# A change to a kernel

A Trainium2 kernel in raw Bass. Each change is traced through the code before it is run; then its result is given, and at the end why.

## The inputs

From the reference program:

~~~python
D_MODEL = 1024
BATCH = 1
SEQ = 256
DEPTH = 1
HEAD_DIM = 64
NSA_HEADS = 8
NSA_KV_HEADS = 2
NSA_GROUP = NSA_HEADS // NSA_KV_HEADS
SB_HEADS = 8
CMP_BLOCK = 32
CMP_STRIDE = 16
CMP_HIDDEN = HEAD_DIM
SEL_BLOCK = 64
SEL_TOPK = 16
WINDOW = 512
NSA_QBLOCK = 64
SB_QBLOCK = 128
N_BUCKETS = 32
MAX_DISTANCE = 128
D_FF = 4 * D_MODEL
EPS = 1e-6
FORCED_BONUS = 1e4
NEG_BLOCK = -1e9
NEG_LOGIT = -1e30
Q_A_W = NSA_HEADS * HEAD_DIM
KV_A_W = NSA_KV_HEADS * HEAD_DIM
GATE_A_W = NSA_HEADS * 3
SB_W = SB_HEADS * HEAD_DIM
IN_SPLITS = (Q_A_W, KV_A_W, KV_A_W, KV_A_W, KV_A_W, KV_A_W, KV_A_W, GATE_A_W, SB_W, SB_W, SB_W, D_MODEL, D_MODEL)
IN_WIDTH = Q_A_W + 6 * KV_A_W + GATE_A_W + 3 * SB_W + 2 * D_MODEL
MEM_LEN = 256
CHUNK = 128
SG_GROUPS = 8
SG_GROUP_DIM = 64
SG_WIDTH = SG_GROUPS * SG_GROUP_DIM
MLA_HEADS = 8
MLA_NOPE = 64
MLA_ROPE = 32
MLA_V = 64
MLA_QK = MLA_NOPE + MLA_ROPE
MLA_Q_RANK = 384
MLA_KV_RANK = 256
MLA_WIDTH = MLA_HEADS * MLA_V
MEM_HEADS = 4
COL_U = 0
def setup_inputs(seed=0):
    out = dict(first_inputs(seed))
    for name, value in second_inputs(seed + 1).items():
        if name != "x":
            out[name + "_2"] = value
    return out
def setup_inputs(seed=0):
    import zlib
    import numpy as np
    out = dict(_drawn_inputs(seed))
    spreads = {}
    factors = {'rel_bias': 3.27,
     'norm1_g': 8.0,
     'norm2_g': 5.325,
     'cmp_k_w1': 3.374,
     'cmp_k_w2': 3.211,
     'q_norm_g': 8.0,
     'k_norm_g': 8.0,
     'ffn1_norm_2': 2.901,
     'mix_norm_2': 2.846,
     'b_gate_2': 21.573,
     'sg_ln_g_2': 39.058,
     'sg_ln_b_2': 64.0,
     'mla_cq_norm_2': 8.0,
     'mla_ckv_norm_2': 8.0,
     'mla_q_norm_2': 8.0,
     'mla_k_norm_2': 8.0,
     'mem_norm_2': 8.0,
     'mem_q_norm_2': 8.0,
     'mem_k_norm_2': 8.0,
     'ffn2_norm_2': 10.623,
     'sg_b_2': 6.536}
    for name, (base, spread) in spreads.items():
        noise = np.random.default_rng([zlib.crc32(name.encode()), seed]).standard_normal(out[name].shape)
        drawn = base * np.exp(spread * noise) if base else spread * noise
        out[name] = __import__('jax').numpy.asarray(drawn.astype(out[name].dtype))
    for name, factor in factors.items():
        out[name] = (out[name] * factor).astype(out[name].dtype)
    return out
~~~

## The kernel

This version passes the check below. Parts that the changes do not touch are left out, as marked.

~~~python
from contextlib import ExitStack
import numpy as np
import concourse.bass as bass
from concourse import mybir
F32 = mybir.dt.float32
F32R = mybir.dt.float32r
I32 = mybir.dt.int32
ACT = mybir.ActivationFunctionType
ALU = mybir.AluOpType
AX = mybir.AxisListType
P = 128
T = 256
TT = T // P
D = 1024
KD = D // P
HD = 64
DFF, DFF2 = 4096, 2816
KF, KF2 = DFF // P, DFF2 // P
# ... lines 19 to 24 left out
SLOT = 8
# ... lines 26 to 31 left out
SQ = 3
RING = 6
HALVES = 4
# ... lines 35 to 49 left out
def span(first, n=P):
# ... lines 51 to 58 left out
def stream_chunks():
# ... lines 60 to 67 left out
    full = [span(k * P) for k in range(KD)]
# ... lines 69 to 153 left out
def shape_constants():
# ... lines 155 to 191 left out
    return m, buckets, {"angle": angle, "phase": phase, "sees_a_block": sees, "eps": np.full((1, P), EPS)}
# ... lines 193 to 204 left out
def proj_names():
# ... lines 206 to 216 left out
    def swiglu(p):
        return [f"{p}{w}{m}" for m in range(KF2) for w in "gu"] + [f"{p}d{m}" for m in range(KD)]
    out += swiglu("f1")
    out += [f"cq{b}" for b in range(3)] + [f"ckv{b}" for b in range(2)] + ["kr"] + [f"qm{b}" for b in range(4)]
# ... lines 221 to 251 left out
def long_names():
    out = [f"sbo{b}" for b in range(4)] + [f"nsao{b}" for b in range(4)] + ["x1_ss", "x2_ss", "x3_ss"]
    out += [f"mlao{b}" for b in range(4)] + [f"memo{b}" for b in range(4)] + ["x4_ss"]
    return out
ROW_X, ROW_MEM, ROW_1, ROW_2, ROW_3, ROW_4 = range(6)
def build(nc, stream, ada, x_t, mem_t, cols_d, mats_d, buckets_d, table_d, pos_d, cmp_w2_d,
# ... lines 258 to 260 left out
    with ExitStack() as ctx:
        def sb(name, shape, dt=F32):
            return ctx.enter_context(nc.sbuf_tensor(name, shape, dt))
        def sem(name):
            return ctx.enter_context(nc.semaphore(name))
        psum = [ctx.enter_context(nc.psum_tensor(f"bank{b}", [P, 512], F32)) for b in range(8)]
        rounded_view = {}
        def sb_split(name, shape):
            first = -(-nc.sbuf_base // 32) * 32
            t = sb(name, shape)
            rounded_view[t.name] = nc.alloc_sbuf_tensor_at(name + "_rounded", shape, F32R, offset=first)
            return t
        def R(ap):
            return bass.AP(rounded_view[ap.tensor.name], ap.offset, ap.ap)
        def both(hi, lo):
            assert hi.tensor.name == lo.tensor.name and lo.offset == hi.offset + T
# ... lines 277 to 282 left out
        rounded = sb_split("rounded", [P, HALVES * SLOT * P])
        ada_ring = sb("ada_ring", [P, ADA_RING, D])
        ada_acc = sb_split("ada_acc", [P, 2, D])
        mod = sb("mod", [P, 48])
        mats = sb_split("mats", [P, len(MATRICES), P])
        ident_rounded = sb("ident_rounded", [P, P], F32R)
        cols = sb("cols", [P, N_COLS])
        half_bias = sb("half_bias", [P, 24])
        c_act = sb("c_act", [P, 2, 8])
        half_column = sb("half_column", [P, 1])
        x = sb("x", [P, KD, T])
        u_both = sb_split("u", [P, 2 * KD, T])
        u, u_lo = u_both[:, 0::2, :], u_both[:, 1::2, :]
# ... lines 296 to 301 stand in the diff
        attn_a, attn_b = shared[:, 24:28, :], shared[:, 28:32, :]
        attn_c = bias[:, 0:4, :]
        k_squares = bias[:, 4:8, :]
        mem_hi, mem_lo = shared[:, 4:12, :], bias
        attn_a_lo1, attn_b_lo1 = pair_k[:, 0:4, :], pair_q[:, 4:8, :]
        attn_a_lo2, attn_c_lo2 = pair_q[:, 0:4, :], bias[:, 4:8, :]
        cmp_sb = attn_a[0:CMP_ROWS, 0, :].rearrange("p (w c) -> p w c", w=2)
        cmp_w2 = attn_a[:, 1, :].rearrange("p (w c) -> p w c", w=2)
        gates, merged = wide[:, 0:24, :], wide[:, 24:32, :]
        merged_lo1, merged_lo2 = wide[:, 16:24, :], pair_k
        mem_n, mem_squares, mem_n_lo = wide[:, 0:8, :], wide[:, 8:16, :], wide[:, 24:32, :]
        squares = sb("squares", [P, SQ, T])
        log_ms = sb("log_ms", [P, T])
        rinv = sb("rinv", [P, 2, T])
        row_rinv = sb("row_rinv", [P, T])
# ... lines 317 to 338 left out
        latent = ada_flat[:, 0:1280].rearrange("p (b t) -> p b t", t=T)
# ... lines 340 to 348 left out
        row_squares = turned[:, :, :, :].rearrange("p a b c -> p (a b c)").rearrange("p (k t) -> p k t", t=T)
        pos_i = sb("pos_i", [P, T], I32)
        rope_n = row_squares[:, 0:4, :]
# ... lines 352 to 361 left out
        slot_full = [sem(f"slot_full{i}") for i in range(RING)]
        slot_used, slot_rounded, slot_split = sem("slot_used"), sem("slot_rounded"), sem("slot_split")
        slot_split_by_pool = sem("slot_split_by_pool")
        ada_full = [sem(f"ada_full{i}") for i in range(ADA_RING)]
        ada_early_full = {(j, k): sem(f"ada_early_full{j}{k}") for j in range(2) for k in range(KD)}
        ada_used, scale_summed = sem("ada_used"), sem("scale_summed")
        bank_full = [sem(f"bank_full{b}") for b in range(8)]
        bank_free = [sem(f"bank_free{b}") for b in range(8)]
        loaded = {n: sem(f"loaded_{n}") for n in ("x", "x_end", "mem", "mem_end", "mem_back", "cols", "mats", "bias_in", "small", "pos", "sg", "bias")}
        mem_stored, mem_summed = sem("mem_stored"), sem("mem_summed")
        c_spread_ready, shift_ready, ident_loaded = sem("c_spread_ready"), sem("shift_ready"), sem("ident_loaded")
        bias_stored, bias_cmp_filled = sem("bias_stored"), sem("bias_cmp_filled")
        stored = sem("stored")
# ... lines 375 to 380 stand in the diff
        u_normed, u_rounded, u_ready = sem("u_normed"), sem("u_rounded"), sem("u_ready")
        mod_ready, half_bias_ready = sem("mod_ready"), sem("half_bias_ready")
        gate_t_ready, tanh_ready = sem("gate_t_ready"), sem("tanh_ready")
        cmp_tanh_ready, cmp_rinv_ready, cmp_k_ready = sem("cmp_tanh_ready"), sem("cmp_rinv_ready"), sem("cmp_k_ready")
        sb_log_ready, softplus_ready, sb_logits_ready = sem("sb_log_ready"), sem("softplus_ready"), sem("sb_logits_ready")
        logits_ready, weights_raw, weights_ready = sem("logits_ready"), sem("weights_raw"), sem("weights_ready")
        merged_raw, merged_rounded, merged_ready = sem("merged_raw"), sem("merged_rounded"), sem("merged_ready")
        silu_ready = sem("silu_ready")
        gate_scaled, half_copied = sem("gate_scaled"), sem("half_copied")
        def gated_before(before):
            return 0 if before == KF else KF2 - 1
        def halves_before(before):
            return KF - W1_WIDE + (0 if before == KF else 2 * KF2 - 1)
        mask_rounded = sem("mask_rounded")
        lines_cleared = sem("lines_cleared")
        hidden_raw, hidden_rounded, hidden_ready = sem("hidden_raw"), sem("hidden_rounded"), sem("hidden_ready")
        latent_ready, k_pe_ready = sem("latent_ready"), sem("k_pe_ready")
        rope_angle_ready, rope_ready = sem("rope_angle_ready"), sem("rope_ready")
        sg_var_ready, sg_dev_ready, sg_ln_ready = sem("sg_var_ready"), sem("sg_dev_ready"), sem("sg_ln_ready")
        sg_ready = sem("sg_ready")
        branches_added = sem("branches_added")
        gelu_ready, raw_gate_ready = sem("gelu_ready"), sem("raw_gate_ready")
        ones_ready = sem("ones_ready")
        act_step, dve_step = sem("act_step"), sem("dve_step")
        def full(eng, name):
            b, k = where[name]
            eng.wait_ge(bank_full[b], k + 1)
# ... lines 408 to 418 left out
        def gathered_blocks(row):
            return KD - 3 if row in (ROW_1, ROW_3) else KD - 1
# ... lines 421 to 425 left out
        def slot_round(q):
            return rounded[:, q % HALVES * SLOT * P:(q % HALVES + 1) * SLOT * P]
        def splitter(split):
            at = {"next": 0}
            def ahead(name, reach=HALVES):
                while at["next"] < len(split_slots) and split_slots[at["next"]] < slot_at[name] + reach:
                    split(at["next"], split_slots[at["next"]])
                    at["next"] += 1
            return ahead
        def bank(name):
            return psum[where[name][0]]
        def free(ins, name):
            ins.then_inc(bank_free[where[name][0]], 1)
        def mat(name):
            return mats[:, MAT[name], :]
        def col(name, i=0, rows=slice(0, P)):
            return cols[rows, AT[name] + i:AT[name] + i + 1]
        def chain(eng, s):
            n = [0]
            def step(ins):
                n[0] += 1
                ins.then_inc(s, 1)
                eng.wait_ge(s, n[0])
            return step
        def backwards(ap, last, n, by=1):
            (step, rows), *middle, (inner, _) = ap.ap
            return bass.AP(ap.tensor, ap.offset + last * inner, [[step, rows], *middle, [-by * inner, n]])
# ... lines 453 to 457 left out
        def _(sp):
# ... lines 459 to 482 left out
            full(sp, "ada0b")
# ... lines 484 to 498 left out
        def _(pe):
            at = {"chunk": 0, "owed": 0, "squares": 0}
# ... lines 501 to 518 left out
            def take(n=1):
                c = at["chunk"]
                slot, first = c // SLOT, c % SLOT * P
                if first == 0:
# ... lines 523 to 525 left out
                return (R(slot_round(nth_split[slot])[:, first:first + n * P]),
                        R(slot_weights(slot)[:, first:first + n * P]))
# ... lines 528 to 532 left out
            def project(name, k, rhs, ready=None):
                ps = claim(name)
                hi, lo = rhs
                for i in range(k):
                    chunk = at["chunk"]
                    w_hi, w_lo = take()
                    if ready:
                        ready(i)
                    give_back(mm(ps[:, 0:T], w_hi, R(hi[:, i, :]), i == 0), chunk)
                    mm(ps[:, 0:T], w_hi, R(lo[:, i, :]))
                    ins = mm(ps[:, 0:T], w_lo, R(hi[:, i, :]), stop=i == k - 1)
                done(ins, name)
            def project_wide(name, k, rhs, ready=None):
                ps = claim(name)
                hi, lo = rhs
                for i in range(k):
                    chunk = at["chunk"]
                    w_hi, w_lo = take()
                    if ready:
                        ready(i)
# ... lines 553 to 572 stand in the diff
                ps = [claim(n) for n in names]
                hi, lo = lhs
                for i in range(k):
                    if halfway and i == k // 2:
                        halfway()
                    chunk = at["chunk"]
                    w_hi, w_lo = take(width // P)
                    if ready:
                        ready(i)
                    for t in range(TT):
                        at_t = slice(t * P, (t + 1) * P)
# ... lines 584 to 587 left out
                        ins = mm(ps[t][:, 0:width], R(lo[:, i, at_t]), w_hi, stop=i == k - 1)
                        if i == k - 1:
                            done(ins, names[t])
            def sum_squares(name, matrix, n=1):
                ps = claim("ss_" + name)
                for i in range(n):
                    q = at["squares"]
                    at["squares"] += 1
                    pe.wait_ge(squares_ready, q + 1)
                    ins = mm(ps[:, 0:T], mat(matrix), squares[:, q % SQ, :], i == 0, i == n - 1)
                done(ins, "ss_" + name)
            def sum_gathered(name, row):
                ps = claim(name)
                pe.wait_ge(row_gathered, row - ROW_1 + 1)
                n = gathered_blocks(row)
                mm(ps[:, 0:T], mat("ones"), row_squares[:, n - 1, :], True)
                for i in range(n, KD):
                    pe.wait_ge(row_squares_ready, row * KD + i + 1)
                    ins = mm(ps[:, 0:T], mat("ones"), row_squares[:, i, :], stop=i == KD - 1)
                done(ins, name)
            def sum_row(name, row, src):
                ps = claim(name)
                for i in range(KD):
                    pe.wait_ge(row_squares_ready, row * KD + i + 1)
                    ins = mm(ps[:, 0:T], mat("ones"), src[:, i, :], i == 0, i == KD - 1)
                done(ins, name)
            def ada_columns(ps, j, first):
                for i in range(KD):
                    ins = mm(ps[:, first + i:first + i + 1], ada_acc[:, j % 2, i * P:(i + 1) * P], half_column[:, :], True, True)
# ... lines 617 to 621 left out
            u_parts, hidden_parts, mem_parts = (u, u_lo), (hidden, hidden_lo), (mem_hi, mem_lo)
# ... lines 623 to 649 left out
            project_tokens(["vsw0", "vsw1"], KD, u_parts, 256, ready=lambda i: pe.wait_ge(u_ready, ROW_X * KD + i + 1))
            project_tokens(["vsb0", "vsb1"], KD, u_parts, 512)
# ... lines 652 to 654 left out
            project("ga", KD, u_parts)
# ... lines 656 to 658 left out
            for n in ("kc", "vc", "ks", "kw"):
                project(n, KD, u_parts)
            pe.wait_ge(loaded["mats"], 16)
            sum_squares("ks", "halves")
            for b in range(4):
                project(f"qa{b}", KD, u_parts)
                sum_squares(f"qa{b - 1}" if b else "kw", "halves")
            for b in range(4):
                project(f"kb{b}", KD, u_parts)
                if b == 0:
                    sum_squares("qa3", "halves")
            for b in range(4):
                project(f"qb{b}", KD, u_parts)
# ... lines 672 to 772 left out
            for h in range(8):
                project(f"ma{h}", KD, u_parts)
# ... lines 775 to 794 left out
            for i in range(8):
                project(f"mb{i}", KD, u_parts)
# ... lines 797 to 803 left out
            nsa_values(3)
            for m in range(KD):
                project(f"up_nsa{m}", 4, (attn_a, attn_a_lo1), (lambda i: evacuated(pe, f"nsao{i}")) if m == 0 else None)
                if m % 2:
                    sum_squares(f"mem_k{m // 2}", "ones")
                project(f"up_sb{m}", 4, (attn_b, attn_b_lo1), (lambda i: evacuated(pe, f"sbo{i}")) if m == 0 else None)
                if m == 0:
                    pe.wait_ge(loaded["mem_back"], 32)
                if m % 2 == 0:
                    project(f"mem_k{m // 2}", KD, mem_parts)
# ... lines 814 to 820 stand in the diff
                    ada_part(5)
# ... lines 822 to 828 stand in the diff
                    project_wide(f"{p}g{m}", KD, u_parts)
                    project_wide(f"{p}u{m}", KD, u_parts)
# ... lines 831 to 841 stand in the diff
            sum_squares("ckv", "ones", 2)
            project("qm0", KD, u_parts)
            project("qm1", KD, u_parts)
            sum_squares("qm0", "ones")
            project("qm2", KD, u_parts)
            sum_squares("qm1", "ones")
            project("qm3", KD, u_parts)
            sum_squares("qm2", "ones")
            evacuated(pe, "kr")
            done(mm(claim("kr_rot")[:, 0:T], mat("rotate"), kr[:, 0, :], True, True), "kr_rot")
            project_tokens(["sv0", "sv1"], KD, u_parts, 512, lambda: sum_squares("qm3", "ones"))
            for h in range(8):
                project(f"uq{h}", 3, (latent, latent_lo), (lambda i: pe.wait_ge(latent_ready, i + 1)) if h == 0 else None)
# ... lines 855 to 861 left out
            kv_latent = (latent[:, 3:5, :], latent_lo[:, 3:5, :])
            for b in range(RAW_GATES):
                project(f"uk{b}", 2, kv_latent, (lambda i: pe.wait_ge(latent_ready, 4 + i)) if b == 0 else None)
                if b == 0:
                    sum_squares("uq7", "q_odd")
                project(f"gate{b}", KD, u_parts)
                sum_k_squares(b)
            project_tokens(["uv0", "uv1"], 2, kv_latent, 512)
            for b in range(2):
                project(f"su{b}", KD, u_parts)
# ... lines 872 to 912 left out
            for b in range(2, 4):
                project(f"su{b}", KD, u_parts)
# ... lines 915 to 919 left out
            for i in range(12):
                if i < 10:
                    project(f"gate{2 * i + RAW_GATES}", KD, u_parts)
                    project(f"gate{2 * i + RAW_GATES + 1}", KD, u_parts)
                elif i == 10:
                    pe.wait_ge(sg_ready, 4)
                    for m in range(KD):
                        project(f"br_a{m}", 4, (attn_a, attn_a_lo2))
                else:
                    for m in range(KD):
# ... lines 930 to 935 left out
                        project(f"br_b{m}", 4, (attn_b, attn_b_lo2), (lambda i: evacuated(pe, f"mlao{i}")) if m == 0 else None)
# ... lines 937 to 948 left out
            def mix_out(m):
                first = T if m in (1, 3) else 0
                return bank(f"mix2_{m}")[:, first:first + T]
# ... lines 952 to 977 left out
        def _(pool):
# ... lines 979 to 989 left out
            def split_slot(q):
                pool.wait_ge(slot_rounded, q + 1)
                w = slot_weights(split_slots[q])
                pool.tensor_tensor(R(w), w, R(slot_round(q)), ALU.subtract).then_inc(slot_split_by_pool, 1)
# ... lines 994 to 998 left out
            pool.wait_ge(u_rounded, (ROW_MEM + 1) * KD)
            pool.dma_start(mem_parts_kept[0], R(mem_n)).then_inc(mem_stored, 16)
            pool.wait_ge(u_ready, (ROW_MEM + 1) * KD)
# ... lines 1002 to 1018 left out
            def gather_squares(row, last):
                for i in range(1, gathered_blocks(row)):
                    split_slots_until(f"{last}{i}")
                    pool.wait_ge(row_squares_ready, row * KD + i + 1)
# ... lines 1023 to 1052 left out
        def _(act):
            n_squares, n_rinv, n_row = [0], [0], [0]
            step = chain(act, act_step)
            a = nc.scalar.activation
            def round_slot(q, n):
# ... lines 1058 to 1060 left out
                a(R(slot_round(q)), slot_weights(n), ACT.Copy).then_inc(slot_rounded, 1)
# ... lines 1062 to 1065 left out
            def taken(name):
                ahead(name)
                evacuated(act, name)
            def square(name):
# ... lines 1070 to 1072 left out
                a(squares[:, n % SQ, :], bank(name)[:, 0:T], ACT.Square).then_inc(squares_ready, 1)
            def inv_rms(name, width, last_reader):
# ... lines 1075 to 1081 left out
                a(rinv[:, n % 2, :], log_ms[:, :], ACT.Exp, scale=-0.5).then_inc(rinv_ready, 1)
                act.wait_ge(rinv_ready, n + 1)
            def row_square(dst, src, ready=None):
                for i in range(KD):
                    if ready:
                        ready(i)
                    a(dst[:, i, :], src[:, i, :], ACT.Square).then_inc(row_squares_ready, 1)
            def row_inv(name, reach=HALVES):
# ... lines 1090 to 1093 left out
                a(row_rinv[:, :], log_ms[:, :], ACT.Exp, scale=-0.5).then_inc(row_rinv_ready, 1)
                act.wait_ge(row_rinv_ready, n_row[0])
            def round_row(row, hi, lo):
                for i in range(KD):
                    act.wait_ge(u_normed, (row - (row > ROW_2)) * KD + i + 1)
                    a(R(hi[:, i, :]), lo[:, i, :], ACT.Copy).then_inc(u_rounded, 1)
            def shift_row(row, shift, meanwhile=None):
                for i in range(KD):
                    if meanwhile and i in (2, 6):
                        ahead(meanwhile, i // 6)
                    act.wait_ge(u_normed, (row - (row > ROW_2)) * KD + i + 1)
                    a(R(u[:, i, :]), u_lo[:, i, :], ACT.Identity,
                      bias=mod[:, shift * 8 + i:shift * 8 + i + 1]).then_inc(u_rounded, 1)
# ... lines 1107 to 1117 left out
            a(c_act[:, 0, :], cols[:, AT["c"]:AT["c"] + 8], ACT.Tanh, scale=0.5).then_inc(c_tanh_ready, 1)
            nc.scalar.preload_act_table_set("natural_log_exp_and_others")
            act.wait_ge(loaded["x"], 16)
            row_square(merged, x, lambda i: act.wait_ge(loaded["x_end"], 16) if i == KD // 2 else None)
            row_inv("x_ss", 0)
            for i in range(KD):
# ... lines 1124 to 1128 left out
                a(R(u[:, i, :]), u_lo[:, i, :], ACT.Identity, bias=mod[:, i:i + 1]).then_inc(u_rounded, 1)
# ... lines 1130 to 1136 left out
            row_square(mem_squares, mem_n, lambda i: act.wait_ge(loaded["mem_end"], 16) if i == KD // 2 else None)
# ... lines 1138 to 1156 left out
            a(ident_rounded[:, :], mat("ident"), ACT.Copy).then_inc(mask_rounded, 1)
            a(R(mat("not_before")), mat("not_before"), ACT.Copy).then_inc(mask_rounded, 1)
# ... lines 1159 to 1179 left out
            for h in range(8):
# ... lines 1181 to 1191 left out
                if h == 1:
# ... lines 1193 to 1198 left out
                    a(vcmp[0:N_CMP, 0, 0:HD], ps[0:N_CMP, 0:HD], ACT.Copy)
                    free(a(vcmp[0:N_CMP, 1, HD:P], ps[0:N_CMP, HD:P], ACT.Copy), "cmp_out_v")
                if h == 2:
                    output("ss_cmp")
                    free(a(cmp_k[:, 2, 0:N_CMP], bank("ss_cmp")[:, 0:N_CMP], ACT.Ln, scale=1.0 / HD, bias=col("eps")), "ss_cmp")
                    taken("ss_cmp")
                    a(cmp_k[:, 3, 0:N_CMP], cmp_k[:, 2, 0:N_CMP], ACT.Exp, scale=-0.5).then_inc(cmp_rinv_ready, 1)
# ... lines 1206 to 1220 left out
            for i in range(8):
                output(f"mb{i}")
                free(a(gates[:, 8 + i, :], bank(f"mb{i}")[:, 0:T], ACT.Tanh, scale=0.5), f"mb{i}")
                if i < 7:
                    nsa_exp(i + 1)
                for br, c in enumerate("sw"):
                    output(f"nsat{i}{c}")
                    ps = bank(f"nsat{i}{c}")
                    a(turned[:, i % 2, br, 0:384], ps[:, 0:384], ACT.Copy)
                    free(a(turned_c[0:N_CMP, i % 2, br, :], ps[0:N_CMP, 384:512], ACT.Copy), f"nsat{i}{c}")
                if i % 2 == 0:
                    taken(f"ma{i + 1}")
                    a(gates[:, i:i + 2, :], gates[:, i:i + 2, :], ACT.Tanh, scale=0.5).then_inc(tanh_ready, 1)
            def round_merged(before, lo, first=None, then=None):
                for m in range(KD):
                    if first:
                        first(m)
                    if before == 0 or m == 0:
                        ahead(f"{'up_sb' if before == 0 else 'br_c'}{m}")
                    act.wait_ge(merged_raw, before + m + 1)
                    a(R(merged[:, m, :]), lo[:, m, :], ACT.Copy).then_inc(merged_rounded, 1)
                    if before and m < KD - 1:
# ... lines 1243 to 1245 left out
            def round_hidden(i):
                a(R(hidden[:, i, :]), hidden_lo[:, i, :], ACT.Copy).then_inc(hidden_rounded, 1)
# ... lines 1248 to 1250 left out
            def memory_key_inv(m):
                b = m // 2
                if m % 2:
                    inv_rms(f"mem_k{b}", P, lambda: taken(f"mem_k{b - 2}" if b >= 2 else f"qa{b + 2}"))
            nc.scalar.preload_act_table_set("natural_log_exp_and_others")
            round_merged(0, merged_lo1, memory_key_inv, memory_key_square)
            row_square(row_squares, x, lambda i: taken(f"mix{i}"))
            row_inv("x1_ss")
            shift_row(ROW_1, 3)
# ... lines 1260 to 1262 left out
            def copy_half(dst, name):
                output(name)
                a(dst, bank(name)[:, T:2 * T], ACT.Copy).then_inc(half_copied, 1)
# ... lines 1266 to 1278 left out
            def round_and_square(row, last, i, gain, after):
# ... lines 1280 to 1282 left out
                a(R(u[:, i, :]), x[:, i, :], ACT.Copy, scale=col(gain, i)).then_inc(u_rounded, 1)
                if after:
                    ahead(after)
                a(row_squares[:, i, :], x[:, i, :], ACT.Square).then_inc(row_squares_ready, 1)
            for i in range(KD):
                if i == 4:
                    nc.scalar.preload_act_table_set("natural_log_exp_and_others")
                round_and_square(ROW_2, "w2_", i, "ffn1_norm_2", None)
            row_inv("x2_ss")
            nc.scalar.preload_act_table_set("silu_and_others")
            def swiglu(p, before):
                for m in range(KF2):
                    if m == 0:
                        taken(f"{p}g0")
                    else:
                        if m >= 2:
                            act.wait_ge(hidden_raw, before + m - 1)
                        copy_half(part[:, m % 2, :], f"{p}g{m}")
                        act.wait_ge(hidden_raw, before + m)
                        round_hidden(m - 1)
                        ahead(f"{p}u{m}")
                        act.wait_ge(gate_scaled, gated_before(before) + m)
                    a(part[:, m % 2, :], part[:, m % 2, :], ACT.Silu).then_inc(silu_ready, 1)
                    copy_half(hidden_lo[:, m, :], f"{p}u{m}")
                ahead(f"{p}u{KF2 - 1}")
# ... lines 1308 to 1326 stand in the diff
            output("kr")
            ps = bank("kr")
            for s in range(2):
                a(k_squares[HI, s, :], ps[HI, 0:T], ACT.Square, scale=0.5 ** 0.5)
                a(k_squares[LO, 2 + s, :], ps[LO, 0:T], ACT.Square, scale=0.5 ** 0.5)
            free(a(kr[:, 0, :], ps[:, 0:T], ACT.Copy, scale=col("mla_k_rope")), "kr")
            inv_rms("ckv", 256, lambda: taken("mem_k3"))
            square("qm0")
            square("qm1")
            inv_rms("qm0", P, lambda: act.wait_ge(latent_ready, 3))
            square("qm2")
            inv_rms("qm1", P, lambda: act.wait_ge(latent_ready, 5))
            square("qm3")
            inv_rms("qm2", P, lambda: taken("qm0"))
            inv_rms("qm3", P, lambda: taken("qm1"))
# ... lines 1342 to 1344 left out
            for h in range(1, 8):
                square(f"uq{h}")
                inv_rms(f"uq{h - 1}", 96, lambda: taken(f"qm{h + 1}") if h < 3 else act.wait_ge(normed, h - 2))
            def k_square(b):
                output(f"uk{b}")
                ps = bank(f"uk{b}")
                a(k_squares[LO, b % 2, :], ps[LO, 0:T], ACT.Square).then_inc(k_squares_ready, 1)
                a(k_squares[HI, 2 + b % 2, :], ps[HI, 0:T], ACT.Square).then_inc(k_squares_ready, 1)
# ... lines 1353 to 1371 left out
            step(a(sg_stat[:, :, 8], sg_stat[:, :, 7], ACT.Ln, bias=col("eps")))
            a(sg_stat[:, :, 9], sg_stat[:, :, 8], ACT.Exp, scale=-0.5).then_inc(sg_dev_ready, 1)
            nc.scalar.preload_act_table_set("exp_and_others")
            def attend(i):
# ... lines 1376 to 1378 left out
                else:
# ... lines 1380 to 1382 left out
                    a(w[:, 0:T], ps[:, 0:T], ACT.Exp, scale=P ** -0.5, bias=stats[:, i % 2, 0, 0:1],
                      accum_out=stats[:, i % 2, 1, 0:1])
                    a(w[:, T:2 * T], ps[:, T:2 * T], ACT.Exp, scale=P ** -0.5, bias=stats[:, i % 2, 0, 1:2],
                      accum_out=stats[:, i % 2, 1, 1:2]).then_inc(weights_raw, 1)
                    act.wait_ge(weights_raw, 8 + i + 1)
                    free(a(stats[:, i % 2, 3, 5:6], stats[:, i % 2, 1, 1:2], ACT.Copy), f"mem{i - 8}")
            act.wait_ge(half_bias_ready, 1)
            def two_gates(first):
                for g in (first, first + 1):
                    output(f"gate{g}")
                    free(a(gates[:, g, :], bank(f"gate{g}")[:, 0:T], ACT.Tanh, scale=0.5, bias=half_bias[:, g:g + 1]), f"gate{g}")
            attend(0)
            for i in range(12):
                if i < 10:
                    two_gates(2 * i + RAW_GATES)
                if i < RAW_GATES:
                    taken(f"gate{i}")
                    a(gates[:, i, :], gates[:, i, :], ACT.Tanh, scale=0.5, bias=half_bias[:, i:i + 1]).then_inc(raw_gate_ready, 1)
# ... lines 1401 to 1412 left out
            swiglu("f2", KF + KF2)
# ... lines 1414 to 1416 left out
        def _(dve):
            v = nc.vector
            step = chain(dve, dve_step)
            n_rinv, n_ada = [0], [0]
            def split_slot(q, n):
# ... lines 1422 to 1425 left out
                v.tensor_tensor(R(w), w, R(slot_round(q)), ALU.subtract).then_inc(slot_split, 1)
            ahead = splitter(split_slot)
            def output(name):
                ahead(name)
                full(dve, name)
            def taken(name):
                ahead(name)
                evacuated(dve, name)
            def split_output(hi, lo, name):
                output(name)
                step(v.tensor_copy(R(hi), bank(name)[:, 0:T]))
# ... lines 1437 to 1449 left out
            def norm_row(hi, lo, src, gain, row, shift=None, meanwhile=None):
                dve.wait_ge(row_rinv_ready, row + 1)
                for i in range(KD):
                    v.scalar_tensor_tensor(out=lo[:, i, :], in0=src[:, i, :], scalar=gain[:, i:i + 1], in1=row_rinv[:, :],
                                           op0=ALU.mult, op1=ALU.mult).then_inc(u_normed, 1)
                if meanwhile:
                    meanwhile()
                for i in range(KD):
                    dve.wait_ge(u_rounded, row * KD + i + 1)
                    if shift is None:
                        ins = v.tensor_tensor(R(lo[:, i, :]), lo[:, i, :], R(hi[:, i, :]), ALU.subtract)
                    else:
                        ins = v.scalar_tensor_tensor(out=R(lo[:, i, :]), in0=lo[:, i, :], scalar=shift[:, i:i + 1],
                                                     in1=R(hi[:, i, :]), op0=ALU.add, op1=ALU.subtract)
                    ins.then_inc(u_ready, 1)
            def gains(name):
                return cols[:, AT[name]:AT[name] + KD]
            def ada_step():
# ... lines 1468 to 1470 left out
                first = k == 0
# ... lines 1472 to 1485 left out
            def ada_scale(at, sums, j, gain, name):
# ... lines 1487 to 1489 left out
                v.tensor_tensor(at, at, gains(gain), ALU.mult).then_inc(mod_ready, 1)
# ... lines 1491 to 1526 left out
            def scale_half(half):
                name, at = f"ada1{'ab'[half]}", slice(4 * half, 4 * half + 4)
                scale = mod[:, 8:16][:, at]
# ... lines 1530 to 1538 left out
            def low_part_of_u(i):
                dve.wait_ge(u_rounded, ROW_X * KD + i + 1)
                v.scalar_tensor_tensor(out=R(u_lo[:, i, :]), in0=u_lo[:, i, :], scalar=mod[:, i:i + 1], in1=R(u[:, i, :]),
                                       op0=ALU.add, op1=ALU.subtract).then_inc(u_ready, 1)
# ... lines 1543 to 1596 left out
            before = mat("before")
            def softplus(h):
# ... lines 1599 to 1604 left out
                v.tensor_tensor(w[:, 2, T:T + P], w[:, 2, T:T + P], before, ALU.mult).then_inc(softplus_ready, 1)
            softplus(0)
            for h in range(8):
                if h == 0:
# ... lines 1609 to 1619 left out
                    for t in range(TT):
                        g = gate_tanh[:, t, :].rearrange("p (h r) -> p h r", r=3)
                        v.tensor_copy(gate_t[:, :, 2 * t:2 * t + 2], g[:, :, 1:3])
                        v.tensor_scalar(gate_t[:, :, 4 + t], g[:, :, 0], col("sees_a_block", t), None, ALU.mult).then_inc(gate_t_ready, 1)
# ... lines 1624 to 1698 left out
            def rest_of_merged(n, m, lo):
                dve.wait_ge(merged_rounded, n + 1)
                v.tensor_tensor(R(lo[:, m, :]), lo[:, m, :], R(merged[:, m, :]), ALU.subtract).then_inc(merged_ready, 1)
            def rest_of_hidden(n, i):
                dve.wait_ge(hidden_rounded, n + 1)
                v.tensor_tensor(R(hidden_lo[:, i, :]), hidden_lo[:, i, :], R(hidden[:, i, :]), ALU.subtract).then_inc(hidden_ready, 1)
            for m in range(KD):
                dve.wait_ge(tanh_ready, m // 2 + 1)
                taken(f"mb{m}")
# ... lines 1708 to 1711 left out
                taken(f"up_nsa{m}")
                taken(f"up_sb{m}")
# ... lines 1714 to 1720 left out
            def add_residual(name, m, gate, half=0, reach=True):
                if reach:
                    ahead(name)
                full(dve, name)
# ... lines 1725 to 1729 left out
            for i in range(KD):
                taken(f"mix{i}")
            ahead("mem_v0", 1)
            norm_row(u, u_lo, x, mod[:, 32:40], ROW_1, mod[:, 24:32], lambda: ahead("mem_v0", 3))
            def rope_steps():
                dve.wait_ge(loaded["pos"], 16)
                step(v.tensor_copy(pos[:, :], pos_i[:, :]))
                yield
                for r in range(4):
                    step(v.tensor_scalar(rope[:, r, :], pos[:, :], col("angle", r), None, ALU.mult))
                    yield
                step(v.tensor_scalar(rope_n, rope[:, :, :], 1.0 / TWO_PI, BIG, ALU.mult, ALU.add))
                yield
                step(v.tensor_scalar(rope_n, rope_n, -BIG, None, ALU.add))
                yield
                for c in (PI_1, PI_2, PI_3):
                    step(v.scalar_tensor_tensor(out=rope[:, :, :], in0=rope_n, scalar=-c, in1=rope[:, :, :], op0=ALU.mult, op1=ALU.add))
                    yield
                for r in range(4):
                    step(v.tensor_scalar(rope[:, r, :], rope[:, r, :], col("phase", r), None, ALU.add))
                    yield
                step(v.tensor_scalar(rope_n, rope[:, :, :], PI_LIMIT, -TWO_PI, ALU.is_gt, ALU.mult))
                yield
                step(v.tensor_tensor(rope[:, :, :], rope[:, :, :], rope_n, ALU.add))
# ... lines 1754 to 1761 left out
            for m in range(KF):
# ... lines 1763 to 1766 left out
                if m < W1_WIDE:
                    taken(f"w1_{m}")
                    v.tensor_tensor(hidden_lo[:, m, :], part[:, m % 2, :], part[:, m % 2, :], ALU.mult).then_inc(hidden_raw, 1)
                else:
                    output(f"w1_{m}")
                    add_half(part[:, m % 2, :], f"w1_{m}", m - W1_WIDE + 1)
                    v.scalar_tensor_tensor(out=hidden_lo[:, m, :], in0=part[:, m % 2, :], scalar=0.0, in1=part[:, m % 2, :],
# ... lines 1774 to 1778 left out
            def add_both(name, m, gate):
                full(dve, name)
                halves = bank(name)[:, :].rearrange("p (h t) -> p h t", h=2)
                step(v.scalar_tensor_tensor(out=x[:, m, :], in0=halves[:, 0, :], scalar=gate, in1=x[:, m, :], op0=ALU.mult, op1=ALU.add))
                free(v.scalar_tensor_tensor(out=x[:, m, :], in0=halves[:, 1, :], scalar=gate, in1=x[:, m, :],
                                            op0=ALU.mult, op1=ALU.add), name)
            def add_and_split(last, gate, gain, row, reach_later=False):
                def low_part(i):
                    dve.wait_ge(u_rounded, row * KD + i + 1)
                    v.scalar_tensor_tensor(out=R(u_lo[:, i, :]), in0=x[:, i, :], scalar=gain[:, i:i + 1], in1=R(u[:, i, :]),
                                           op0=ALU.mult, op1=ALU.subtract).then_inc(u_ready, 1)
                for m in range(KD):
                    if not reach_later:
                        ahead(f"{last}{m}")
                    if last == "w2_":
                        add_both(f"{last}{m}", m, gate(m))
                    else:
                        add_residual(f"{last}{m}", m, gate(m), int(m in (1, 3)), False)
                    if m:
                        low_part(m - 1)
                    if reach_later:
                        ahead(f"{last}{m}")
# ... lines 1801 to 1806 stand in the diff
                    output(f"{p}g{m}")
                    if m == 0:
                        free(v.tensor_tensor(part[:, 0, :], bank(f"{p}g0")[:, 0:T], row_rinv[:, :], ALU.mult), f"{p}g0")
                    else:
                        add_half(part[:, m % 2, :], f"{p}g{m}", halves_before(before) + 2 * m)
                        v.tensor_tensor(part[:, m % 2, :], part[:, m % 2, :], row_rinv[:, :], ALU.mult).then_inc(gate_scaled, 1)
                        rest_of_hidden(before + m - 1, m - 1)
                    output(f"{p}u{m}")
                    add_half(hidden_lo[:, m, :], f"{p}u{m}", halves_before(before) + 2 * m + 1)
                    step(v.tensor_tensor(hidden_lo[:, m, :], hidden_lo[:, m, :], row_rinv[:, :], ALU.mult))
                    dve.wait_ge(silu_ready, before - KF + m + 1)
                    v.tensor_tensor(hidden_lo[:, m, :], hidden_lo[:, m, :], part[:, m % 2, :], ALU.mult).then_inc(hidden_raw, 1)
                rest_of_hidden(before + KF2 - 1, KF2 - 1)
                for m in range(KD):
                    ahead(f"{p}d{m}")
# ... lines 1822 to 1831 stand in the diff
                r = take_rinv()
# ... lines 1833 to 1840 stand in the diff
            dve.wait_ge(rope_ready, 1)
            output("kr_rot")
            taken("kr")
            step(v.tensor_tensor(kr[:, 1, :], kr[:, 0, :], rope[:, ROPE_C, :], ALU.mult))
            free(v.tensor_tensor(part[:, 0, :], bank("kr_rot")[:, 0:T], rope[:, ROPE_S, :], ALU.mult), "kr_rot")
            taken("kr_rot")
            v.tensor_tensor(kr[:, 1, :], kr[:, 1, :], part[:, 0, :], ALU.add).then_inc(k_pe_ready, 1)
            dve.wait_ge(k_pe_ready, 1)
            def mla_q_gain(h):
                dve.wait_ge(squares_ready, 19 + h + 1)
# ... lines 1851 to 1853 left out
                free(v.scalar_tensor_tensor(out=part[:, h % 2, :], in0=bank(f"uq{h}")[:, 0:T],
                                            scalar=col("mla_q_odd" if odd else "mla_q_even"), in1=rope[:, ROPE_QO if odd else ROPE_QE, :],
                                            op0=ALU.mult, op1=ALU.mult), f"uq{h}")
            def mla_q_norm(h):
                taken(f"uq{h}")
# ... lines 1859 to 1865 left out
            for h in range(8):
# ... lines 1867 to 1869 left out
                ins = v.scalar_tensor_tensor(out=pair_k[own, h, :], in0=bank(name)[own, 0:T], scalar=col("mla_k_nope", 0, own),
# ... lines 1871 to 1876 left out
            for t in range(TT):
                step(v.bn_stats(sg_stat[:, t, 0:6], sg_v[:, t, :]))
                ins = v.bn_aggr(sg_stat[:, t, 6:8], sg_stat[:, t, 0:6])
            ins.then_inc(sg_var_ready, 1)
            def sg_norm():
# ... lines 1882 to 1884 left out
                for t in range(TT):
                    s = sg_v[:, t, :]
                    step(v.tensor_scalar(s, s, sg_stat[:, t, 6:7], sg_stat[:, t, 9:10], ALU.subtract, ALU.mult))
                    step(v.tensor_tensor(s, s, sg_ln[:, 0, :], ALU.mult))
                    v.tensor_tensor(s, s, sg_ln[:, 1, :], ALU.add).then_inc(sg_ln_ready, 1)
            def logits(i):
# ... lines 1891 to 1893 left out
                if i < 8:
# ... lines 1895 to 1897 left out
                    scale = 96 ** -0.5
                    v.scalar_tensor_tensor(out=w[:, 0:P], in0=ps[:, 0:P], scalar=scale, in1=mat("not_after"), op0=ALU.mult, op1=ALU.add)
                    v.tensor_scalar(w[:, P:T], ps[:, P:T], scale, None, ALU.mult)
                    free(v.scalar_tensor_tensor(out=w[:, T:384], in0=ps[:, T:384], scalar=scale, in1=mat("not_after"),
                                                op0=ALU.mult, op1=ALU.add), name)
                    taken(name)
                    v.tensor_reduce(out=st[:, 0, 0:1], in_=w[:, 0:P], axis=AX.X, op=ALU.max, negate=True)
                    v.tensor_reduce(out=st[:, 0, 1:2], in_=w[:, P:384], axis=AX.X, op=ALU.max, negate=True).then_inc(logits_ready, 1)
                else:
                    name = f"mem{i - 8}"
                    output(name)
                    step(v.tensor_reduce(out=st[:, 0, 2:4], in_=bank(name)[:, :].rearrange("p (t k) -> p t k", t=2),
# ... lines 1910 to 1920 left out
            def gate_branch(dst, g, name, reach=True):
                if g < RAW_GATES:
                    dve.wait_ge(raw_gate_ready, g + 1)
                else:
                    taken(f"gate{g}")
                if reach:
                    ahead(name)
                full(dve, name)
                free(v.scalar_tensor_tensor(out=dst, in0=gates[:, g, :], scalar=1.0, in1=bank(name)[:, 0:T],
                                            op0=ALU.add, op1=ALU.mult), name)
            def spatial_output(b, c):
                if c == 0:
                    taken(f"su{b}")
# ... lines 1934 to 1939 left out
                if c == TT - 1:
                    taken(name)
                    step(v.tensor_copy(R(attn_a[:, b, :]), attn_a_lo2[:, b, :]))
                    v.tensor_tensor(R(attn_a_lo2[:, b, :]), attn_a_lo2[:, b, :], R(attn_a[:, b, :]), ALU.subtract).then_inc(sg_ready, 1)
            def add_branch(m):
                taken(f"br_b{m}")
# ... lines 1946 to 2047 left out
~~~

## The check

Each version is built for the chip and then run in the instruction-level simulator with its race detector on. The run must end, and the outputs must be finite and agree with the reference within bounds. A version can fail by a data race, a semaphore race, a deadlock, NaN or inf, wrong values, a read of memory that it has not written, or a refusal by the build. The simulator fills memory that was never written with NaN and refuses most reads of bytes that still belong to an earlier tile. The race detector takes semaphore waits and drains, with what follows from them, as order. Queue order serves between TensorE's matmuls and transposes, except in the row-tile case below; on another engine it does not order a compute instruction's write after an earlier compute instruction's read, whatever the distance. It also counts as data races, when nothing orders them, two engines on one PSUM bank and 32-partition quadrant, reads included; two matmuls from different row tiles of one tiling mode into one bank and quadrant; and two Pool instructions in which different Q7 cores both read or both write the same 16 partitions, the cores being counted from each operand's start partition. A wait on an engine's compute instruction covers its earlier compute instructions. Most reads of SBUF or PSUM bytes last written under another tensor's name are refused, padding included.

## Change 1, to the kernel above

~~~diff
--- before.py
+++ after.py
@@ -296,6 +296,7 @@
         body = sb_split("body", [P, 64, T])
         shared, wide = body[:, 0:32, :], body[:, 32:64, :]
         hidden, hidden_lo = body[:, 0::2, :], body[:, 1::2, :]
+        raw, raw_lo = hidden[:, KF2:KF2 + KD, :], hidden_lo[:, KF2:KF2 + KD, :]
         pair_k = shared[:, 0:8, :]
         pair_q = shared[:, 8:16, :]
         bias = shared[:, 16:24, :]
@@ -375,6 +376,7 @@
         c_tanh_ready = sem("c_tanh_ready")
         zeros_ready, lines_ready, sg_w_ready = sem("zeros_ready"), sem("lines_ready"), sem("sg_w_ready")
         squares_ready, k_squares_ready = sem("squares_ready"), sem("k_squares_ready")
+        raw_rounded, raw_ready = sem("raw_rounded"), sem("raw_ready")
         row_squares_ready, row_rinv_ready = sem("row_squares_ready"), sem("row_rinv_ready")
         row_gathering, row_gathered = sem("row_gathering"), sem("row_gathered")
         rinv_ready, normed = sem("rinv_ready"), sem("normed")
@@ -553,20 +555,22 @@
                     give_back(mm(ps[:, 0:2 * T], w_hi, both(hi[:, i, :], lo[:, i, :]), i == 0), chunk)
                     ins = mm(ps[:, 0:T], w_lo, R(hi[:, i, :]), stop=i == k - 1)
                 done(ins, name)
-            def project_first(name, rhs, row):
+            def project_first(name, rhs, rounded, ready, before, halfway=None):
                 ps = claim(name)
                 hi, lo = rhs
                 chunk = at["chunk"]
                 w_hi, w_lo = take(KD)
                 for i in range(KD):
                     c = slice(i * P, (i + 1) * P)
-                    pe.wait_ge(u_rounded, row * KD + i + 1)
+                    pe.wait_ge(rounded, before + i + 1)
                     ins = mm(ps[:, 0:T], w_hi[:, c], R(hi[:, i, :]), i == 0)
                     if i == 0:
                         give_back(ins, chunk)
                     mm(ps[:, 0:T], w_lo[:, c], R(hi[:, i, :]))
+                if halfway:
+                    halfway()
                 for i in range(KD):
-                    pe.wait_ge(u_ready, row * KD + i + 1)
+                    pe.wait_ge(ready, before + i + 1)
                     ins = mm(ps[:, 0:T], w_hi[:, i * P:(i + 1) * P], R(lo[:, i, :]), stop=i == KD - 1)
                 done(ins, name)
             def project_tokens(names, k, lhs, width, halfway=None, ready=None):
@@ -814,7 +818,7 @@
             for m in range(KD):
                 project(f"mix{m}", KD, (merged, merged_lo1), (lambda i: pe.wait_ge(merged_ready, i + 1)) if m == 0 else None)
             project_tokens(["mem_v0", "mem_v1"], KD, mem_parts, 512, lambda: sum_gathered("x1_ss", ROW_1))
-            project_first("w1_0", u_parts, ROW_1)
+            project_first("w1_0", u_parts, u_rounded, u_ready, ROW_1 * KD)
             for m in range(1, KF):
                 (project_wide if m >= W1_WIDE else project)(f"w1_{m}", KD, u_parts)
                 if m == 9:
@@ -822,7 +826,7 @@
             for m in range(KD):
                 project_wide(f"w2_{m}", KF, hidden_parts, (lambda i: pe.wait_ge(hidden_ready, i + 1)) if m == 0 else None)
             def swiglu(p, row, before):
-                project_first(f"{p}g0", u_parts, row)
+                project_first(f"{p}g0", u_parts, u_rounded, u_ready, row * KD)
                 sum_gathered(f"x{row - ROW_1 + 1}_ss", row)
                 project_wide(f"{p}u0", KD, u_parts)
                 for m in range(1, KF2):
@@ -831,11 +835,11 @@
                 for m in range(KD):
                     project_wide(f"{p}d{m}", KF2, hidden_parts, (lambda i: pe.wait_ge(hidden_ready, before + i + 1)) if m == 0 else None)
             swiglu("f1", ROW_2, KF)
-            sum_gathered("x3_ss", ROW_3)
-            project_first("cq0", u_parts, ROW_3)
-            project("cq1", KD, u_parts)
-            project("cq2", KD, u_parts)
-            project("ckv0", KD, u_parts)
+            raw_parts = (raw, raw_lo)
+            project_first("cq0", raw_parts, raw_rounded, raw_ready, 0, lambda: sum_gathered("x3_ss", ROW_3))
+            project("cq1", KD, raw_parts)
+            project("cq2", KD, raw_parts)
+            project_first("ckv0", u_parts, u_rounded, u_ready, ROW_3 * KD)
             sum_squares("cq", "ones", 3)
             project("ckv1", KD, u_parts)
             project("kr", KD, u_parts)
@@ -1308,19 +1312,25 @@
                 act.wait_ge(hidden_raw, before + KF2)
                 round_hidden(KF2 - 1)
             swiglu("f1", KF)
+            def round_raw(i):
+                taken(f"f1d{i}")
+                a(R(raw[:, i, :]), x[:, i, :], ACT.Copy, scale=col("mix_norm_2", i)).then_inc(raw_rounded, 1)
+            for i in range(4):
+                round_raw(i)
             ahead("f1d4")
             act.wait_ge(rope_angle_ready, 1)
             a(rope[:, :, :], rope[:, :, :], ACT.Sin).then_inc(rope_ready, 1)
-            ahead("f1d6")
             nc.scalar.preload_act_table_set("natural_log_exp_and_others")
-            row_square(row_squares, x, lambda i: taken(f"f1d{i}"))
+            row_square(row_squares, x, lambda i: round_raw(i) if i >= 4 else None)
             row_inv("x3_ss")
             round_row(ROW_3, u, u_lo)
             def latent_block(i, name, gain, k):
                 square(name)
                 free(a(latent[:, i, :], bank(name)[:, 0:T], ACT.Copy, scale=col(gain, k)), name)
             for b in range(3):
-                latent_block(b, f"cq{b}", "mla_cq_norm_2", b)
+                n_squares[0] += 1
+                taken(f"cq{b}")
+                a(squares[:, (n_squares[0] - 1) % SQ, :], latent[:, b, :], ACT.Square).then_inc(squares_ready, 1)
             inv_rms("cq", 384, lambda: taken("mem_k2"))
             latent_block(3, "ckv0", "mla_ckv_norm_2", 0)
             latent_block(4, "ckv1", "mla_ckv_norm_2", 1)
@@ -1801,6 +1811,16 @@
                 evacuated(dve, f"{last}{KD - 1}")
                 low_part(KD - 1)
             add_and_split("w2_", lambda m: mod[:, 40 + m:41 + m], gains("ffn1_norm_2"), ROW_2)
+            def raw_low_part(i):
+                dve.wait_ge(raw_rounded, i + 1)
+                v.scalar_tensor_tensor(out=R(raw_lo[:, i, :]), in0=x[:, i, :], scalar=gains("mix_norm_2")[:, i:i + 1],
+                                       in1=R(raw[:, i, :]), op0=ALU.mult, op1=ALU.subtract).then_inc(raw_ready, 1)
+            def scale_raw(b):
+                full(dve, f"cq{b}")
+                free(v.tensor_tensor(latent[:, b, :], bank(f"cq{b}")[:, 0:T], row_rinv[:, :], ALU.mult), f"cq{b}")
+            def scale_first_two():
+                scale_raw(0)
+                scale_raw(1)
             def swiglu(p, row, before):
                 dve.wait_ge(row_rinv_ready, row + 1)
                 for m in range(KF2):
@@ -1822,10 +1842,13 @@
                     for _ in range(5):
                         next(steps, None)
                     add_both(f"{p}d{m}", m, 0.5)
-                for m in range(KD):
-                    taken(f"{p}d{m}")
+                    if m:
+                        raw_low_part(m - 1)
+                raw_low_part(KD - 1)
             swiglu("f1", ROW_2, KF)
-            norm_row(u, u_lo, x, gains("mix_norm_2"), ROW_3)
+            ahead("cq0")
+            norm_row(u, u_lo, x, gains("mix_norm_2"), ROW_3, None, scale_first_two)
+            scale_raw(2)
             for first, n, last, sums, meanwhile in ((0, 3, "cq2", "ss_cq", "ckv1"), (3, 2, "ckv1", "ss_ckv", "qm0")):
                 taken(last)
                 ahead(sums)
@@ -1833,8 +1856,13 @@
                 for i in range(first, first + n):
                     ahead(meanwhile)
                     z, lo = latent[:, i, :], latent_lo[:, i, :]
-                    step(v.tensor_tensor(lo, z, r, ALU.mult))
-                    step(v.tensor_tensor(R(z), z, r, ALU.mult))
+                    if first == 0:
+                        gain = col("mla_cq_norm_2", i)
+                        step(v.scalar_tensor_tensor(out=lo, in0=z, scalar=gain, in1=r, op0=ALU.mult, op1=ALU.mult))
+                        step(v.scalar_tensor_tensor(out=R(z), in0=z, scalar=gain, in1=r, op0=ALU.mult, op1=ALU.mult))
+                    else:
+                        step(v.tensor_tensor(lo, z, r, ALU.mult))
+                        step(v.tensor_tensor(R(z), z, r, ALU.mult))
                     v.tensor_tensor(R(lo), lo, R(z), ALU.subtract).then_inc(latent_ready, 1)
             for b in range(4):
                 normalise(f"qm{b}", [qa[:, b, :]], "mem_q_norm_2")
~~~

### Trace

1. Hunks, in order.
- Views `raw`, `raw_lo`: `hidden` and `hidden_lo` blocks 22 to 29, which are body rows 44, 46..58 and 45, 47..59.
- Two semaphores, `raw_rounded` and `raw_ready`.
- `project_first` takes its semaphores, a base count and `halfway`.
- The w1_0 and g0 calls are rewritten with the same numbers.
- PE: cq0..cq2 read `raw`; x3_ss is summed inside cq0; ckv0 becomes `project_first` on `u`.
- ACT: `round_raw`; `ahead("f1d6")` is dropped; cq squares are read from `latent`.
- DVE: `raw_low_part`, `scale_raw`; the `taken` loop is removed; `norm_row` gets a `meanwhile`.
- DVE: the cq gain moves into the normalisation.

2. Are body rows 44..59 free in this window? f1 uses `hidden` blocks 0..21, rows 0..43. w2 read all 32 blocks, rows 0..63. `round_raw(0)` first does `taken("f1d0")`, and bank f1d0 fills after every w2 matmul; the Trainium skill's TensorE page states that matmuls start and complete in program order. So w2's reads are over. ACT's own earlier read of `hidden_lo` fed `hidden_ready`, which PE consumed. Later users of `gates` rows 44..55 write after a gate bank fills, and PE reaches those after cq2. Some views and DMAs sit in left-out lines (rope, sg loads); nothing printed puts them on these rows in this window.

3. Who writes the operands first, and under which name? `a(R(raw[:, i, :]), x...)` and `out=R(raw_lo...)` write through the rounded view; PE reads `R(hi)` and `R(lo)`, and DVE reads `R(raw)`. One name throughout. `project`, not `project_wide`, is used, so `both` is not involved. All operands are SBUF fp32 or float32r, as in the existing `low_part`.

4. Order on `x`. DVE trip m=0: `add_both` f1d0, no low part. ACT: bank_free f1d0, then rounds, raw_rounded=1. Trip m=1: `add_both` f1d1, then `raw_low_part(0)` waits raw_rounded 1. Its read of x[0] follows the second add through bank_free and ACT. Last: `raw_low_part(7)` waits 8, hence f1d7 evacuated. The removed `taken` loop gave that same order to `norm_row`'s reads of x; the wait on 8 now gives it.

5. Can DVE and ACT lock? ACT performs `round_raw(0..3)`, `ahead("f1d4")`, then waits `rope_angle_ready`. DVE at m=5 needs raw_rounded 5, which lies after that wait. Rope steps run five per trip; 15 yields are printed before the left-out tail. Before this change DVE's `ahead("f1d5")` already needed rounding that ACT issues only after the same rope wait, so the angle had to be ready by trip 4. By trip 4, 25 calls have run. The new wait asks no more.

6. Does dropping `ahead("f1d6")` starve PE? f1d uses 22 chunks a block. Counting slots from f1d0, f1d7 starts at chunk 154, slot 19, and ends at 175, slot 21. A block starting at chunk offset r of a slot covers at most slots s to s+3, and `taken("f1d{m}")` calls `ahead` to s+3 or further before it waits for the evacuation. Block m is therefore fully rounded before ACT blocks on it. For f1d7 the reach is slot 24, which is cq2's slot. DVE's `ahead` reaches the same. Pool's gather now gets its squares with ACT needing PE less far along (f1d4 rather than f1d6).

7. Alignment and release. 176 chunks are 22 slots exactly; cq0, cq1, cq2 take slots 22, 23, 24, ckv0 slot 25 with first=0. `take(KD)` thus spans one slot. `give_back` is called with the slot's first chunk, as for cq0; its body is left out.

8. x3_ss inside cq0. PE's first loop needs raw_rounded 1..8, none of which needs row_rinv. Then `halfway` needs row_gathered and row squares 6..8; ACT makes square 7 right after `round_raw(7)`. x3_ss is in the long list and cq0 in the projection list, so the open cq0 group is not the one cleared, unless their banks coincide, which the left-out table decides; mem_v and x1_ss are nested likewise. The second loop needs raw_ready 8, which DVE gives before `ahead("cq0")`.

9. DVE `ahead("cq0")` reaches slot 25 and needs ACT to round it. ACT's `row_inv("x3_ss")` takes a reach of HALVES; its `ahead` line and `slot_at["x3_ss"]` are left out. With f1d7 ending on a slot boundary, x3_ss falls at slot 22, reach 25. Rounding 25 needs slot 21's half freed, and cq0's first matmul does that before `halfway`. No cycle results on that reading.

10. After row_rinv: DVE writes u_lo (f1's readers are done), u_normed 8; `scale_raw(0)` and `(1)` wait banks cq0 and cq1, which need slots 22, 23 and raw only. ACT's `round_row` needs u_normed only. Then u_ready for ROW_3, `scale_raw(2)`. ckv0 waits u_rounded and u_ready at ROW_3*KD+8, both given without ckv0. ACT `taken("cq2")` waits `scale_raw(2)`, which needs u_rounded, already given by `round_row`. Circular? Not so.

11. `latent` is written by DVE and squared by ACT after bank_free. DVE overwrites z only after ss_cq's rinv, which follows those squares. Slot indices: n_squares rises by one and (n-1)%3 equals the old n%3; the three cq squares keep `19 + h + 1` valid. The three square slots were last read by mem_k sums, and `inv_rms` has run for mem_k3.

12. Values. raw is x times gain without the row factor; the factor is per token, so bank times `row_rinv` gives cq. Squares were of cq before its gain, and still are. The gain now enters in `scalar=gain` for both lo and R(z), once each. In `z`, lo is stepped before the in-place write.

13. No fault follows from the printed lines. The riskiest access is the write of raw over w2's rows, closed by `taken("f1d{i}")`; the riskiest wait is `ahead("cq0")`, whose counterpart in `row_inv` is partly unseen. The forecast is that the check is passed.

Verdict before the run: it passes the check (chance of passing: 77 in 100).

### Result

The version read memory that it had not written, or went out of bounds.

~~~text
RuntimeError: Attempt to read data for sbuf tensor body_rounded_54 (id: 25) accessed memory that's potentially conflicting with
  - body (line 263, 
~~~

## Trying a fix

The message, cut after `body (line 263,`, refuses a read through `body_rounded_54` of bytes last written as `body`. `raw` and `raw_lo` newly put live operands on body rows 44..59. `round_raw` and `raw_low_part` write them through `R`, and PE and DVE read them through `R`, so their own names agree. Likely another view, written in left-out lines or by the rope or sg work, shares those rows; step 2 dismissed that case. The line setting it off is the definition of `raw, raw_lo`. The repair has to supply sixteen rows free from f1d0 to cq2. Shifting within rows 44..63 still guesses at unseen owners. `u_both` is idle after f1's last up matmul, provided `norm_row` overwrites it only after cq2 has read it.

~~~diff
--- before.py
+++ after.py
@@ -297,5 +297,5 @@
         shared, wide = body[:, 0:32, :], body[:, 32:64, :]
         hidden, hidden_lo = body[:, 0::2, :], body[:, 1::2, :]
-        raw, raw_lo = hidden[:, KF2:KF2 + KD, :], hidden_lo[:, KF2:KF2 + KD, :]
+        raw, raw_lo = u, u_lo
         pair_k = shared[:, 0:8, :]
         pair_q = shared[:, 8:16, :]
@@ -1324,4 +1324,5 @@
             row_square(row_squares, x, lambda i: round_raw(i) if i >= 4 else None)
             row_inv("x3_ss")
+            ahead("cq0")
             round_row(ROW_3, u, u_lo)
             def latent_block(i, name, gain, k):
@@ -1819,7 +1820,4 @@
                 full(dve, f"cq{b}")
                 free(v.tensor_tensor(latent[:, b, :], bank(f"cq{b}")[:, 0:T], row_rinv[:, :], ALU.mult), f"cq{b}")
-            def scale_first_two():
-                scale_raw(0)
-                scale_raw(1)
             def swiglu(p, row, before):
                 dve.wait_ge(row_rinv_ready, row + 1)
@@ -1848,6 +1846,8 @@
             swiglu("f1", ROW_2, KF)
             ahead("cq0")
-            norm_row(u, u_lo, x, gains("mix_norm_2"), ROW_3, None, scale_first_two)
-            scale_raw(2)
+            dve.wait_ge(row_rinv_ready, ROW_3 + 1)
+            for b in range(3):
+                scale_raw(b)
+            norm_row(u, u_lo, x, gains("mix_norm_2"), ROW_3)
             for first, n, last, sums, meanwhile in ((0, 3, "cq2", "ss_cq", "ckv1"), (3, 2, "ckv1", "ss_ckv", "qm0")):
                 taken(last)
~~~

The raw parts leave `body`; bank f1d0 orders their writes after every f1 read of `u`. `scale_raw(2)` waits for cq2 before `norm_row` writes `u_lo`, and `u_normed` carries that to ACT's write of `u`. The new risk is a deadlock: cq2 now precedes the normalisation, so slot 24 must be rounded and split earlier. ACT's added `ahead("cq0")` reaches slot 25. Pool's share and left-out aliases of `u` remain unseen, but passing is the likelier outcome. Chance of passing: 72 in 100.

The patched version failed with a data race.

~~~text
RaceCondition: Single-core race (core 0)
READ(x) without proper synchronization with prior op WRITE(x) which is DVE instruction #1413, but this READ is only synchronized with DVE instructions through #1412.
Prior Instruction I-13611 : DVE TensorScalarPtr wait:S[dve_step]>=189 out=[dt.float32@x_set+1792:[[2048, 128], [1, 256]]] in=[dt.float32@bank2_set+256:[[512, 128], [1, 256]], 0.5, dt.float32@x_set+1792:[[2048, 128], [1, 256]]] op0=AluOpType.mult reverse0=False op1=AluOpType.add reverse1=False apply_transpose=False is_tensor_scalar_addr=False is_scalar_tensor_tensor=True is_tensor_tensor_scan=False negate_second_output=False  update:S[bank_free2]++1
[cut]
~~~

### A second try, on top of the first

The first try named the wrong cause; its move to `u` only hid the real one. DVE's `swiglu` is shared, so `raw_low_part` also runs for `f2`. There `raw_rounded` already stands at 8 and every wait passes. Offset 1792 is x block 7; the 0.5 add into it from `bank2`, #1413, raises only `bank_free2`. The step before it, #1412, covers blocks 0 to 6, but the final `raw_low_part(KD - 1)` has no wait for #1413; the removed `taken` loop had one. In the unpatched change the same f2 call read `R(raw[:, 0, :])`, body row 44, which is `gates[:, 12, :]` written as `body`: the first message. A repair must confine the raw work to f1 and give f2 its `taken` loop back. The placement and `scale_first_two` were sound and are restored.

~~~diff
--- before.py
+++ after.py
@@ -297,5 +297,5 @@
         shared, wide = body[:, 0:32, :], body[:, 32:64, :]
         hidden, hidden_lo = body[:, 0::2, :], body[:, 1::2, :]
-        raw, raw_lo = u, u_lo
+        raw, raw_lo = hidden[:, KF2:KF2 + KD, :], hidden_lo[:, KF2:KF2 + KD, :]
         pair_k = shared[:, 0:8, :]
         pair_q = shared[:, 8:16, :]
@@ -1324,5 +1324,4 @@
             row_square(row_squares, x, lambda i: round_raw(i) if i >= 4 else None)
             row_inv("x3_ss")
-            ahead("cq0")
             round_row(ROW_3, u, u_lo)
             def latent_block(i, name, gain, k):
@@ -1820,4 +1819,7 @@
                 full(dve, f"cq{b}")
                 free(v.tensor_tensor(latent[:, b, :], bank(f"cq{b}")[:, 0:T], row_rinv[:, :], ALU.mult), f"cq{b}")
+            def scale_first_two():
+                scale_raw(0)
+                scale_raw(1)
             def swiglu(p, row, before):
                 dve.wait_ge(row_rinv_ready, row + 1)
@@ -1841,13 +1843,15 @@
                         next(steps, None)
                     add_both(f"{p}d{m}", m, 0.5)
-                    if m:
+                    if m and before == KF:
                         raw_low_part(m - 1)
-                raw_low_part(KD - 1)
+                if before == KF:
+                    raw_low_part(KD - 1)
+                else:
+                    for m in range(KD):
+                        taken(f"{p}d{m}")
             swiglu("f1", ROW_2, KF)
             ahead("cq0")
-            dve.wait_ge(row_rinv_ready, ROW_3 + 1)
-            for b in range(3):
-                scale_raw(b)
-            norm_row(u, u_lo, x, gains("mix_norm_2"), ROW_3)
+            norm_row(u, u_lo, x, gains("mix_norm_2"), ROW_3, None, scale_first_two)
+            scale_raw(2)
             for first, n, last, sums, meanwhile in ((0, 3, "cq2", "ss_cq", "ckv1"), (3, 2, "ckv1", "ss_ckv", "qm0")):
                 taken(last)
~~~

With `before == KF` the raw reads and writes happen once, in f1, where `raw_rounded` orders them behind the adds. For f2 the `taken` loop again splits the remaining slots as the passing kernel did. Both messages are explained by the one f2 call. What remains is the restored placement in rows 44..59, whose users in left-out lines could still race, and the numerical comparison, which neither run reported. Chance of passing: 90 in 100.

The patched version passed the check.

The run confirms that confining the raw work to f1 clears both refusals; it was not run on a chip. The patch cures the fault and keeps the change's overlap. DVE's f2 call, on which try 2 rests, is left out, and try 1 guessed at unseen views. "splits the remaining slots" is false of the `taken` loop: the printed `ahead(f"{p}d{m}")` has already reached those slots. The run had the guard and the restored loop together, so that f2 "must" have its `taken` loop back is not shown.

## Why change 1 failed

Two rules decide the case. By the stated check, most reads of SBUF or PSUM bytes last written under another tensor's name are refused. On a semaphore that is never reset or lowered, a wait for at least a count blocks only until the count is first reached, so a later pass through the same wait gets no new order from it: nothing written since that count was reached is covered. Once the views lay in `u`, that missing order showed on `x`: the check takes waits and drains as order, and queue order on DVE does not stand in for them.

Before the change, `def swiglu(p, row, before):` on DVE touched no `raw` rows, and its `taken` loop followed the last add in either pass.

On a chip the views are the same bytes. The call would write junk into odd rows 45 to 59, whereas f2's `hidden` and `hidden_lo` use rows 0 to 43, and `raw_ready` gets no further printed wait. By the printed lines only the checker objects (not run).

The trace in hindsight. Step 3 went wrong: "One name throughout." It followed the writers and readers of `raw` for f1 only. Step 4 likewise began at "DVE trip m=0: `add_both` f1d0" and ended at f1d7, as if the edited loop ran once, and said of the removed `taken` loop only what it had ordered in f1. The header `def swiglu(p, row, before):`, the names `f"{p}d{m}"` and ACT's `swiglu("f2", KF + KF2)` showed a second pass. Step 2 even placed `gates` on rows 44 to 55 and noted that they are written later, but did not ask whether `raw` is read again after that. Step 13's "No fault follows from the printed lines" rests on that omission.

The contrast was in the diff: PE's `project_first("cq0", raw_parts, ...)` and ACT's `round_raw` stand outside their `swiglu`, while DVE's call stands inside.

Step 10's "u_normed 8" is a count for this row alone: for ROW_3 = 4 the waited value is (4 − 1)·8 + 8 = 32. The chunk figures of steps 6 and 7 (154, 175, 176 = 22·8) recount correctly, and the placement on rows 44 to 59 that step 2 examined stands in the patched version.

To carry over. When a change adds work to a helper shared by several passes, or removes a wait from it, trace every call: check that, where a later call needs order, some wait counts the work of that call, and under which view name the bytes it reads were last written by then.
